# A change to a kernel

A Trainium2 kernel in Tile. Each change is traced through the code before it is run; then its result is given, and at the end why.

## The inputs

From the reference program:

~~~python
D_MODEL = 2048
BATCH = 1
SEQ = 256
DEPTH = 1
HEAD_DIM = 128
H_A = 4
H_B = 6
H_C = 6
N_HEADS = H_A + H_B + H_C
H_SOFT = H_B + H_C
MIX_WIDTH = N_HEADS * HEAD_DIM
N_BRANCH = 3
D_FF = -(-(8 * D_MODEL) // (3 * 256)) * 256
Q_BLOCK = 128
MOBA_BLOCK = 256
MOBA_TOPK = 3
MOBA_Q_CHUNK = 32
DILATIONS = ((128, 1), (512, 4), (2048, 16))
BAND_BLOCK = 128
N_BUCKETS = 32
MAX_DISTANCE = 2048
RMS_EPS = 1e-6
NEG_INF = -1e30
kernel_name = 'hybrid_sb_moba_dilated_block'
_drawn_inputs = setup_inputs
def setup_inputs(seed: int = 0) -> dict:
    key = jax.random.key(seed)
    ks = jax.random.split(key, 11)
    def nrm(k, shape, s):
        return jax.random.normal(k, shape, jnp.float32) * s
    return {
        'x': nrm(ks[0], (BATCH, SEQ, D_MODEL), 1.0),
        'g_mix': 1.0 + nrm(ks[1], (DEPTH, D_MODEL), 0.02),
        'w_in': nrm(ks[2], (DEPTH, D_MODEL, 3 * MIX_WIDTH + N_BRANCH * D_MODEL), D_MODEL ** -0.5),
        'q_gain': 1.0 + nrm(ks[3], (DEPTH, H_SOFT, HEAD_DIM), 0.02),
        'k_gain': 1.0 + nrm(ks[4], (DEPTH, H_SOFT, HEAD_DIM), 0.02),
        'w_branch': nrm(ks[5], (DEPTH, MIX_WIDTH, D_MODEL), (MIX_WIDTH / N_BRANCH) ** -0.5),
        'w_out': nrm(ks[6], (DEPTH, D_MODEL, D_MODEL), D_MODEL ** -0.5),
        'g_ffn': 1.0 + nrm(ks[7], (DEPTH, D_MODEL), 0.02),
        'w_gu': nrm(ks[8], (DEPTH, D_MODEL, 2 * D_FF), D_MODEL ** -0.5),
        'w_down': nrm(ks[9], (DEPTH, D_FF, D_MODEL), D_FF ** -0.5),
        'rel_bias': nrm(ks[10], (N_BUCKETS, H_SOFT), 0.5),
    }
def setup_inputs(seed=0):
    import zlib
    import numpy as np
    out = dict(_drawn_inputs(seed))
    spreads = {}
    factors = {'g_mix': 5.4, 'q_gain': 8.0, 'k_gain': 8.0, 'g_ffn': 4.011}
    for name, (base, spread) in spreads.items():
        noise = np.random.default_rng([zlib.crc32(name.encode()), seed]).standard_normal(out[name].shape)
        drawn = base * np.exp(spread * noise) if base else spread * noise
        out[name] = __import__('jax').numpy.asarray(drawn.astype(out[name].dtype))
    for name, factor in factors.items():
        out[name] = (out[name] * factor).astype(out[name].dtype)
    return out
~~~

## The kernel

This version passes the check below.

~~~python
from contextlib import ExitStack
import numpy as np
import concourse.bass as bass
import concourse.tile as tile
from concourse import mybir
from concourse._compat import with_exitstack
F32 = mybir.dt.float32
F32R = mybir.dt.float32r
AF = mybir.ActivationFunctionType
ALU = mybir.AluOpType
AX = mybir.AxisListType
PSUM = bass.MemoryType.PSUM
DRAM = bass.MemoryType.DRAM
P = 128
D = 2048
S = 256
NT = S // P
KT = D // P
HD = 128
H_A, H_B, H_C = 4, 6, 6
NH = H_A + H_B + H_C
H_SOFT = H_B + H_C
D_FF = 5632
NF = D_FF // P
NB = 512
EPS = 1e-6
SCALE = HD ** -0.5
N_BUCKETS = 32
MAX_DISTANCE = 2048
NEG = -1e30
NDIST = 3 * P - 1
PAR_AT = (0, KT, 2 * KT, 2 * KT + H_SOFT, 2 * KT + 2 * H_SOFT)
NPAR = PAR_AT[-1]
def distance_tables():
    d = 2 * P - 1 - np.arange(NDIST)
    exact = N_BUCKETS // 2
    df = np.maximum(d, 1).astype(np.float32)
    large = exact + (
        np.log(df / np.float32(exact)) / np.float32(np.log(MAX_DISTANCE / exact)) * np.float32(N_BUCKETS - exact)
    ).astype(np.int32)
    bucket = np.where(d < exact, np.maximum(d, 0), np.minimum(large, N_BUCKETS - 1))
    onehot = ((bucket[None, :] == np.arange(N_BUCKETS)[:, None]) & (d >= 0)[None, :]).astype(np.float32)
    count = (d <= P).astype(np.int64) + (d % 4 == 0) + (d % 16 == 0)
    causal = np.where(d >= 0, 0.0, NEG)
    dilated = np.where((d >= 0) & (count > 0), np.log(np.maximum(count, 1)), NEG)
    extra = np.concatenate([np.tile(causal, (H_B, 1)), np.tile(dilated, (H_C, 1))])
    return onehot, extra.astype(np.float32)
@with_exitstack
def hybrid_block(ctx: ExitStack, tc: tile.TileContext, x, w_in, w_branch, w_out, w_gu, w_down, rel_bias, xT, gains,
                 onehot, extra, out):
    nc = tc.nc
    x, out = x[0], out[0]
    w_in, w_branch, w_out, w_gu, w_down = (w[0] for w in (w_in, w_branch, w_out, w_gu, w_down))
    consts = ctx.enter_context(tc.tile_pool(name="consts", bufs=1))
    small = ctx.enter_context(tc.tile_pool(name="small", bufs=2))
    acc = ctx.enter_context(tc.tile_pool(name="acc", bufs=2, space=PSUM))
    tr = ctx.enter_context(tc.tile_pool(name="tr", bufs=2, space=PSUM))
    pat = ExitStack()
    att = pat.enter_context(tc.tile_pool(name="att", bufs=1, space=PSUM))
    dram = ctx.enter_context(tc.tile_pool(name="dram", bufs=1, space=DRAM))
    consts.tile([P, 344], F32, name="fill")
    par = consts.tile([P, NPAR], F32, name="par")
    nc.scalar.dma_start(par, gains)
    g1, g2, q_gain, k_gain = (par[:, a:b] for a, b in zip(PAR_AT, PAR_AT[1:]))
    ident = consts.tile([P, P], F32, name="ident")
    nc.gpsimd.memset(ident, 0.0)
    tc.keep_in_program_order(nc.gpsimd.affine_select(out=ident, in_=ident, compare_op=ALU.not_equal, fill=1.0, base=0,
                                                     pattern=[[-1, P]], channel_multiplier=1))
    def pool(stack, name, side, bufs=1):
        return stack.enter_context(tc.tile_pool(name=name, bufs=bufs, side=side, reuse_waits="tile"))
    h2_stack, ph1, pm, pgx = ExitStack(), ExitStack(), ExitStack(), ExitStack()
    LINE = 512
    pool(ctx, "rim", "right").tile([P, (LINE - 32) // 4], F32, name="rim")
    wpool = pool(ctx, "wpool", "right", 5)
    scratch = pool(ctx, "scratch", "right", 12)
    gx = pool(pgx, "gx", "right", 2)
    def half_kb(dt=F32):
        return scratch.tile([P, NB], dt, name="sc")
    turn = ["ps", "qs"]
    def banks():
        turn.reverse()
        return [acc.tile([P, NB], F32, name=turn[1]) for _ in range(2)]
    def fetch(dst, src):
        tc.keep_in_program_order(nc.sync.dma_start(dst, src))
    def split(hi, lo, src, pin=False):
        for op in nc.scalar.copy(hi, src), nc.vector.tensor_sub(lo, src, hi.bitcast(F32)):
            if pin:
                tc.keep_in_program_order(op)
    def raw_weights(w, row0, c, col0):
        raw = wpool.tile([P, 2, NB], F32, name="w_raw", bufs=4)
        src = w[row0 + c * P: row0 + (c + 2) * P, col0: col0 + NB].rearrange("(k p) n -> p k n", p=P)
        return raw, nc.sync.dma_start(raw, src)
    def weights(w, row0, k0, nk, col0):
        for c in range(k0, nk, 2):
            raw = raw_weights(w, row0, c, col0)[0]
            hi = wpool.tile([P, 2, NB], F32R, name="w_hi")
            lo = wpool.tile([P, 2, NB], F32R, name="w_lo")
            split(hi, lo, raw)
            for k in range(2):
                yield c + k, hi[:, k, :], lo[:, k, :]
    stages, slow_stages = [], []
    def advance(queue):
        while queue:
            try:
                next(queue[0])
                return
            except StopIteration:
                queue.pop(0)
    def finish_stages(queue):
        while queue:
            advance(queue)
    def project(acts, k0, w, row0, nk, col0, ps=None, done=0, last=1):
        ps = ps or banks()
        held = []
        for k, w_hi, w_lo in weights(w, row0, done, nk, col0):
            if k:
                advance(stages)
            if k % 2 == 0 and k:
                advance(slow_stages)
            held.append((k, w_hi, w_lo))
            if k < nk - last or k == nk - 1:
                for t in range(NT):
                    for kk, hi, lo in held:
                        product(ps[t], *acts.plain(t, k0 + kk), hi, lo, kk == 0, kk == nk - 1)
                held = []
        return ps
    def product(ps, ah, al, wh, wl, start=False, stop=False):
        how = dict(skip_group_check=True)
        nc.tensor.matmul(ps, ah, wh, start=start, stop=False, **how)
        nc.tensor.matmul(ps, ah, wl, start=False, stop=False, **how)
        nc.tensor.matmul(ps, al, wh, start=False, stop=stop, **how)
    def rsqrt_mean(dst, ss, n, cols):
        v = small.tile([P, cols], F32, name=f"rs_v{cols}")
        nc.vector.tensor_scalar(v, ss, 1.0 / n, EPS, op0=ALU.mult, op1=ALU.add)
        y = small.tile([P, cols], F32, name=f"rs_y{cols}")
        nc.scalar.activation(y, v, AF.Ln)
        nc.scalar.activation(y, y, AF.Exp, scale=-0.5)
        t = small.tile([P, cols], F32, name=f"rs_t{cols}")
        for it in range(2):
            nc.vector.tensor_mul(t, y, y)
            nc.vector.tensor_mul(t, t, v)
            nc.vector.tensor_scalar(t, t, -0.5, 1.5, op0=ALU.mult, op1=ALU.add)
            nc.vector.tensor_mul(dst if it else y, y, t)
    def transpose4(src):
        pt = tr.tile([P, 4, P], F32, name="tr")
        for i in range(4):
            nc.tensor.transpose(pt[:, i, :], src[:, i * P:(i + 1) * P], ident)
        return pt
    class Columns:
        def __init__(self, pl, name, nk):
            self.hi, self.lo = (pl.tile([P, nk, S], F32R, name=f"{name}_{n}") for n in ("hi", "lo"))
        def put(self, c, t, src):
            k, q = slice(4 * c, 4 * c + 4), slice(t * P, (t + 1) * P)
            split(self.hi[:, k, q], self.lo[:, k, q], src)
        def plain(self, t, k):
            return self.hi[:, k, t * P:(t + 1) * P], self.lo[:, k, t * P:(t + 1) * P]
    def sums(t0, t1, pin=False):
        a11, a12, a21, a22 = (a[:, 2 * kh:2 * kh + 2, :] for a in (t0, t1) for kh in range(2))
        first = nc.vector.tensor_sub(a22, a21, a22)
        if pin:
            tc.keep_in_program_order(first)
        nc.vector.tensor_sub(a21, a11, a21)
        nc.vector.tensor_sub(a11, a22, a11)
        nc.vector.tensor_add(a12, a12, a11)
    SUM_AT = {3: (1, 0), 5: (1, 1), 6: (0, 0), 7: (0, 1)}
    class Sums:
        def __init__(self, pl, name, wc, alloc=True):
            self.wc, self.name, self.s = wc, name, {}
            if alloc:
                for c in wc:
                    self.place(pl, c)
        def place(self, pl, c):
            self.s[c] = [pl.tile([P, 4, S], F32R, name=f"{self.name}_s{n}{c}") for n in ("hi", "lo")]
        def put_sums(self, c, t0, t1, whole=None):
            sums(t0, t1)
            if whole is not None:
                split(*self.s[c], whole)
            else:
                for t, a in enumerate((t0, t1)):
                    split(*[x[:, :, t * P:(t + 1) * P] for x in self.s[c]], a)
        def form(self, f, c, j):
            if f in SUM_AT:
                kh, t = SUM_AT[f]
                return [x[:, 2 * kh + j, t * P:(t + 1) * P] for x in self.s[c]]
            return self.plain(*{1: (0, 4 * c + j), 2: (0, 4 * c + 2 + j), 4: (1, 4 * c + 2 + j)}[f])
    class Chunks(Sums):
        def __init__(self, pl, name, n, wc, alloc=True):
            super().__init__(pl, name, wc, False)
            self.t = {}
            if alloc:
                for c in range(n):
                    self.place(pl, c)
        def place(self, pl, c):
            if c in self.wc:
                super().place(pl, c)
                self.t[c] = [[pl.tile(sh, F32R, name=f"{self.name}_{t}{n}{c}") for n in ("hi", "lo")]
                             for t, sh in enumerate(([P, 4, P], [P, 2, P]))]
            else:
                self.t[c] = [pl.tile([P, 4, S], F32R, name=f"{self.name}_{n}{c}") for n in ("hi", "lo")]
        def put(self, c, t, src, pin=False):
            if c in self.wc:
                split(*self.t[c][t], src[:, 2:4] if t else src, pin)
            else:
                split(*[x[:, :, t * P:(t + 1) * P] for x in self.t[c]], src, pin)
        def plain(self, t, k):
            c, i = k // 4, k % 4
            if c in self.wc:
                return [x[:, i - 2 if t else i] for x in self.t[c][t]]
            return [x[:, i, t * P:(t + 1) * P] for x in self.t[c]]
    class Both(Sums):
        def __init__(self, pl, cols, wc):
            super().__init__(pl, "b", wc)
            self.plain = cols.plain
    WC = (0, 1)
    def load(w, k, col0, pl=None):
        raw = pl.tile([P, 2, NB], F32, name="g_raw", bufs=6 if pl is gx else 4) if pl else wpool.tile([P, 2, NB], F32, name="w_raw", bufs=4)
        (nc.sync.dma_start if w is w_down else fetch)(raw, w[k * P:(k + 2) * P, col0:col0 + NB].rearrange("(k p) n -> p k n", p=P))
        return raw
    def parts(src):
        hi = wpool.tile([P, 2, NB], F32R, name="w_hi")
        lo = wpool.tile([P, 2, NB], F32R, name="w_lo")
        split(hi, lo, src)
        advance(stages)
        split_count[0] += 1
        if split_count[0] % 2:
            advance(slow_stages)
        for step in at_split.pop(split_count[0], ()):
            step()
        return hi, lo
    split_count = [0]
    at_split = {}
    def snapshot(ps):
        sb = half_kb()
        nc.scalar.copy(sb, ps)
        return sb
    def add_into(dsts, srcs):
        for d, a in zip(dsts, srcs):
            tc.keep_in_program_order(nc.vector.tensor_add(d, d, a))
    def quarter(acts, w, kh, col0):
        return [load(w, 4 * c + 2 * kh, col0, gx) for c in acts.wc]
    def begin_pair(acts, w, colA, colB):
        b11, b12 = (quarter(acts, w, 0, col0) for col0 in (colA, colB))
        p11 = [parts(b) for b in b11]
        u = [gx.tile([P, 2, NB], F32, name="u") for _ in acts.wc]
        for a, b, d in zip(b11, b12, u):
            nc.vector.tensor_add(d, a, b)
        b21 = quarter(acts, w, 1, colA)
        return p11, b12, u, b21, [parts(b) for b in b21]
    def project_pair(acts, w, colA, colB, begun=None, nxt=None):
        cols = (colA, colB)
        X, Y = banks()
        Z, V = others()
        def form(ps, f, srcs, start, stop, split=False):
            for i, c in enumerate(acts.wc):
                wh, wl = srcs[i] if split else parts(srcs[i])
                for j in range(2):
                    product(ps, *acts.form(f, c, j), wh[:, j], wl[:, j], start and i + j == 0,
                            stop and i + j == len(acts.wc))
        def rest(n, k, p0, p1, start=False, stop=False, raw=None):
            wh, wl = parts(raw or load(w, k, cols[n]))
            for t, ps in ((1, p1), (0, p0)):
                for j in range(2):
                    product(ps, *acts.plain(t, k + j), wh[:, j], wl[:, j], bool(start and t == 1 and j == 0), stop and j == 1)
        ks = [k for c in range(KT // 4) if c not in acts.wc for k in (4 * c, 4 * c + 2)]
        p11, b12, u, b21, p21 = begun or begin_pair(acts, w, colA, colB)
        form(X, 1, p11, True, True, True)
        s1 = snapshot(X)
        form(Y, 2, p21, True, False, True)
        form(Z, 5, u, True, True)
        z5 = snapshot(Z)
        first = [load(w, k, cols[1]) for k in ks[:2]]
        b22 = quarter(acts, w, 1, colB)
        rest(1, ks[0], Z, V, start=True, raw=first[0])
        rest(1, ks[1], Z, V, raw=first[1])
        add_into(u, b22)
        form(X, 6, u, False, True)
        x2 = snapshot(X)
        rest(1, ks[2], Z, V)
        add_into(b12, b22)
        form(X, 7, b12, False, True)
        x3 = snapshot(X)
        rest(1, ks[3], Z, V, stop=True)
        nc.vector.tensor_sub(z5, z5, x3)
        c22 = half_kb()
        nc.vector.tensor_add(c22, V, z5)
        form(Z, 3, b22, False, True)
        c12 = half_kb()
        nc.vector.tensor_sub(c12, Z, x2)
        for k in ks[:2]:
            rest(0, k, Y, X)
        add_into(u, b21)
        form(X, 4, u, False, False)
        for k in ks[2:]:
            rest(0, k, Y, X, stop=k == ks[-1])
        ahead = begin_pair(*nxt) if nxt else None
        c11 = half_kb()
        nc.vector.tensor_add(c11, Y, s1)
        return (c11, X, c12, c22), ahead
    def idle(n):
        nothing = tr.tile([P, NB], F32, name="tr")
        for _ in range(n):
            tc.keep_in_program_order(nc.tensor.matmul(nothing, zeros[:, :P], zeros, start=True, stop=True))
    x1 = dram.tile([NT, P, D], F32, name="x1")
    p1 = pool(ph1, "p1", "left")
    o_raw = p1.tile([P, NH, S], F32, name="o_raw")
    h = Columns(p1, "h", KT)
    hs = Both(p1, h, WC)
    pa = pool(pat, "pa", "left", 2)
    zeros = half_kb(F32R)
    nc.vector.memset(zeros.bitcast(F32), 0.0)
    def load_x(c, queue):
        xc = [half_kb() for _ in range(NT)]
        for t in range(NT):
            queue(xc[t], x[t * P:(t + 1) * P, c * NB:(c + 1) * NB])
        return xc
    def squares(xc, dst, c):
        for t in range(NT):
            nc.scalar.activation(half_kb(), xc[t], AF.Square, accum_out=dst[:, t, c:c + 1])
    ss1 = small.tile([P, NT, 4], F32, name="ss1", bufs=1)
    rstd = small.tile([P, NT], F32, name="rstd", bufs=1)
    gq = consts.tile([P, H_SOFT], F32, name="gq")
    V0 = 2 * NH * HD
    FIRST = 8
    raws, his, los = ([wpool.tile([P, 2, NB], dt, name=f"w_{n}", bufs=bufs) for _ in range(FIRST // 2)]
                      for n, dt, bufs in (("raw", F32, 4), ("hi", F32R, 5), ("lo", F32R, 5)))
    RAW, W_HI, W_LO = ([t[k // 2][:, k % 2] for k in range(FIRST)] for t in (raws, his, los))
    x_raw = o_raw
    def fetch_x(k, n):
        fetch(x_raw[:, k:k + n, :], xT[:, k:k + n, :])
    nc.scalar.preload_act_table_set("natural_log_exp_and_others")
    for k in range(FIRST):
        fetch_x(k, 1)
        fetch(RAW[k], w_in[k * P:(k + 1) * P, V0:V0 + NB])
    fetch_x(FIRST, 4)
    idle(7)
    def x_high(k):
        nc.scalar.activation(h.hi[:, k, :], x_raw[:, k, :], AF.Copy, scale=g1[:, k:k + 1])
    def x_low(k):
        nc.vector.scalar_tensor_tensor(h.lo[:, k, :], x_raw[:, k, :], g1[:, k:k + 1], h.hi[:, k, :].bitcast(F32),
                                       op0=ALU.mult, op1=ALU.subtract)
    ps0 = banks()
    how = dict(skip_group_check=True, stop=False)
    with tc.manual_schedule(engines={mybir.EngineType.PE, mybir.EngineType.DVE, mybir.EngineType.Activation}):
        for k in range(FIRST):
            x_high(k)
            nc.scalar.copy(W_HI[k], RAW[k])
            x_low(k)
            nc.vector.tensor_sub(W_LO[k], RAW[k], W_HI[k].bitcast(F32))
            for lo, w in ((0, W_HI), (1, W_HI), (0, W_LO)):
                for t in range(NT):
                    nc.tensor.matmul(ps0[t], h.plain(t, k)[lo], w[k], start=k + lo == 0 and w is W_HI, **how)
    def rest_of_x():
        fetch_x(FIRST + 4, 4)
        for k in range(FIRST, KT):
            x_high(k)
            x_low(k)
            yield
    def first_norm():
        rows = []
        for c in range(4):
            rows.append(load_x(c, fetch))
            yield
            if c:
                squares(rows[c - 1], ss1, c - 1)
            yield
        squares(rows[3], ss1, 3)
        yield
        sst = small.tile([P, NT], F32, name="sst", bufs=1)
        nc.vector.tensor_reduce(sst, ss1, op=ALU.add, axis=AX.X)
        rsqrt_mean(rstd, sst, D, NT)
        yield
    def sums_of_h():
        for _ in range(2):
            yield
        for c in WC:
            chunk = x_raw[:, 4 * c:4 * c + 4, :]
            tc.keep_in_program_order(nc.vector.tensor_mul(chunk, chunk, g1[:, 4 * c:4 * c + 4, None].to_broadcast([P, 4, S])))
            yield
            sums(*(chunk[:, :, t * P:(t + 1) * P] for t in range(NT)), True)
            yield
            split(*hs.s[c], chunk)
            yield
    stages.append(rest_of_x())
    slow_stages.append(sums_of_h())
    before = pa.tile([P, P], F32, name="before", bufs=1)
    nc.gpsimd.memset(before, 1.0)
    nc.gpsimd.affine_select(out=before, in_=before, compare_op=ALU.is_gt, fill=0.0, base=0,
                            pattern=[[1, P]], channel_multiplier=-1)
    neg_after = pa.tile([P, P], F32, name="neg_after", bufs=1)
    nc.gpsimd.memset(neg_after, -1.0)
    nc.gpsimd.affine_select(out=neg_after, in_=neg_after, compare_op=ALU.is_gt, fill=0.0, base=0,
                            pattern=[[-1, P]], channel_multiplier=1)
    neg_ones = pa.tile([P, P], F32, name="neg_ones", bufs=1)
    nc.gpsimd.memset(neg_ones, -1.0)
    vec = dram.tile([H_SOFT, NDIST], F32, name="vec")
    def parameters():
        nc.vector.tensor_mul(gq, q_gain, k_gain)
        nc.vector.tensor_scalar(gq, gq, SCALE, None, op0=ALU.mult)
        yield
        oh_sb, ex_sb, rb_sb = (half_kb() for _ in range(3))
        nc.gpsimd.dma_start(oh_sb[:N_BUCKETS, :NDIST], onehot)
        nc.gpsimd.dma_start(ex_sb[:H_SOFT, :NDIST], extra)
        nc.gpsimd.dma_start(rb_sb[:N_BUCKETS, :H_SOFT], rel_bias)
        yield
        yield
        pb = tr.tile([P, 4 * P], F32, name="tr")
        nc.tensor.matmul(pb[:H_SOFT, :NDIST], rb_sb[:N_BUCKETS, :H_SOFT], oh_sb[:N_BUCKETS, :NDIST], start=True, stop=True)
        nc.vector.tensor_add(ex_sb[:H_SOFT, :NDIST], ex_sb[:H_SOFT, :NDIST], pb[:H_SOFT, :NDIST])
        nc.gpsimd.dma_start(vec, ex_sb[:H_SOFT, :NDIST])
        yield
    stages.append(parameters())
    def backwards(a):
        return a[..., ::-1]
    W0, W1 = 2 * S, 2 * P
    def diag_blocks(a):
        return (a[:, 0:W0].rearrange("p (h q) -> p h q", h=2)[:, :, 0:P],
                a[:, W0:W0 + W1].rearrange("p (h q) -> p h q", h=2))
    def finish(h0, po):
        nc.scalar.copy(o_raw[:, h0:h0 + 2, :], po)
    def stick_breaking(hl, qT, kT, v):
        z = att.tile([P, 2 * NB], F32, name="att")
        for i in range(2):
            nc.tensor.matmul(z[:, i * S:(i + 1) * S], kT[:, hl + i, 0:P], qT[:, hl + i, :], start=True, stop=True)
        for i in range(2):
            nc.tensor.matmul(z[:, W0 + i * P:W0 + (i + 1) * P], kT[:, hl + i, P:S], qT[:, hl + i, P:S],
                             start=True, stop=True)
        n = W0 + W1
        l = pa.tile([P, n], F32, name="p", bufs=1)
        nc.scalar.activation(l, z[:, :n], AF.Abs)
        nc.scalar.activation(l, l, AF.Exp, scale=-1.0)
        nc.scalar.activation(l, l, AF.Ln, bias=1.0)
        sp = pa.tile([P, n], F32, name="pT", bufs=1)
        nc.vector.scalar_tensor_tensor(sp, z[:, :n], 0.0, l, op0=ALU.max, op1=ALU.add)
        lb = l
        nc.vector.scalar_tensor_tensor(lb, z[:, :n], 0.0, l, op0=ALU.min, op1=ALU.subtract)
        mask = before[:, None, :].to_broadcast([P, 2, P])
        for blk in diag_blocks(sp):
            nc.vector.tensor_mul(blk, blk, mask)
        yield
        yield
        yield
        c = att.tile([P, 2 * NB], F32, name="att")
        nc.tensor.matmul(c[:, 0:W0], neg_after, sp[:, 0:W0], start=True, stop=False)
        for i in range(2):
            nc.tensor.matmul(c[:, i * S + P:(i + 1) * S], neg_ones, sp[:, W0 + i * P:W0 + (i + 1) * P],
                             start=False, stop=i == 1)
        nc.tensor.matmul(c[:, W0:n], neg_after, sp[:, W0:n], start=True, stop=True)
        nc.vector.tensor_add(lb, lb, c[:, :n])
        nc.scalar.activation(lb, lb, AF.Exp)
        for blk in diag_blocks(lb):
            nc.vector.tensor_mul(blk, blk, mask)
        yield
        yield
        po = tr.tile([P, 2, S], F32, name="tr")
        for i in range(2):
            cols = slice((hl + i) * HD, (hl + i + 1) * HD)
            nc.tensor.matmul(po[:, i, :], v[:, 0, cols], lb[:, i * S:(i + 1) * S], start=True, stop=False)
            nc.tensor.matmul(po[:, i, P:S], v[:, 1, cols], lb[:, W0 + i * P:W0 + (i + 1) * P],
                             start=False, stop=True)
        finish(hl, po)
    def softmax_pair(h0, hl, qT, kT, v, bias):
        s = att.tile([P, 2 * NB], F32, name="att")
        for i in range(2):
            nc.tensor.matmul(s[:, i * S:(i + 1) * S], qT[:, hl + i, P:S], kT[:, hl + i, :], start=True, stop=True)
        for i in range(2):
            nc.tensor.matmul(s[:, W0 + i * P:W0 + (i + 1) * P], qT[:, hl + i, 0:P], kT[:, hl + i, 0:P],
                             start=True, stop=True)
        n = W0 + W1
        p = pa.tile([P, n], F32, name="p", bufs=1)
        nc.vector.tensor_add(p[:, 0:W0].rearrange("p (h k) -> p h k", h=2),
                             s[:, 0:W0].rearrange("p (h k) -> p h k", h=2), bias)
        nc.vector.tensor_add(p[:, W0:n].rearrange("p (h k) -> p h k", h=2),
                             s[:, W0:n].rearrange("p (h k) -> p h k", h=2), bias[:, :, P:S])
        st = pa.tile([P, 3, 4], F32, name="sm_st")
        nc.vector.tensor_reduce(st[:, 0, 0:2], p[:, 0:W0].rearrange("p (h k) -> p h k", h=2), op=ALU.max,
                                axis=AX.X, negate=True)
        nc.vector.tensor_reduce(st[:, 0, 2:4], p[:, W0:n].rearrange("p (h k) -> p h k", h=2), op=ALU.max,
                                axis=AX.X, negate=True)
        spans = [slice(0, S), slice(S, W0), slice(W0, W0 + P), slice(W0 + P, n)]
        for j, sl in enumerate(spans):
            nc.scalar.activation(p[:, sl], p[:, sl], AF.Exp, bias=st[:, 0, j:j + 1], accum_out=st[:, 1, j:j + 1])
        nc.vector.reciprocal(st[:, 2, :], st[:, 1, :])
        for j, sl in enumerate(spans):
            nc.vector.tensor_scalar(p[:, sl], p[:, sl], st[:, 2, j:j + 1], None, op0=ALU.mult)
        for _ in range(5):
            yield
        pT2 = pa.tile([P, 6 * P], F32, name="pT", bufs=1)
        pTs = [pT2[:, :3 * P], pT2[:, 3 * P:]]
        for i in range(2):
            pt = tr.tile([P, 4 * P], F32, name="tr")
            nc.tensor.transpose(pt[:, 0:P], p[:, W0 + i * P:W0 + (i + 1) * P], ident)
            nc.tensor.transpose(pt[:, P:2 * P], p[:, i * S:i * S + P], ident)
            nc.tensor.transpose(pt[:, 2 * P:3 * P], p[:, i * S + P:(i + 1) * S], ident)
            nc.scalar.copy(pTs[i].rearrange("p (b q) -> p b q", b=3),
                           backwards(pt[:, :3 * P].rearrange("p (b q) -> p b q", b=3)))
            yield
        yield
        po = tr.tile([P, 2, S], F32, name="tr")
        for i in range(2):
            cols = slice((hl + i) * HD, (hl + i + 1) * HD)
            nc.tensor.matmul(po[:, i, :], v[:, 0, cols], pTs[i][:, 0:S], start=True, stop=False)
            nc.tensor.matmul(po[:, i, P:S], v[:, 1, cols], pTs[i][:, S:3 * P], start=False, stop=True)
        finish(h0, po)
    def rows_to_columns(g, sbs, dst):
        if g:
            ss = pa.tile([P, 4 * NT * 2], F32, name="ss", bufs=1)
            for i, sb in enumerate(sbs):
                junk = half_kb()
                for hd in range(4):
                    cols = slice(hd * HD, (hd + 1) * HD)
                    nc.scalar.activation(junk[:, cols], sb[:, cols], AF.Square,
                                         accum_out=ss[:, 4 * i + hd:4 * i + hd + 1])
                yield
            rr = pa.tile([P, 4 * NT * 2], F32, name="rr", bufs=1)
            rsqrt_mean(rr, ss, HD, 4 * NT * 2)
            yield
        for i, sb in enumerate(sbs):
            if g:
                sb3 = sb.rearrange("p (h d) -> p h d", h=4)
                nc.vector.tensor_mul(sb3, sb3, rr[:, 4 * i:4 * i + 4, None].to_broadcast([P, 4, HD]))
            yield
            j, t = divmod(i, NT)
            pt = transpose4(sb)
            d = dst[j][:, :, t * P:(t + 1) * P]
            if j:
                nc.scalar.copy(d, pt)
            elif g:
                hs = 4 * g - H_A
                nc.vector.tensor_mul(d, backwards(pt), gq[:, hs:hs + 4, None].to_broadcast([P, 4, P]))
            else:
                nc.scalar.activation(d, pt, AF.Copy, scale=SCALE)
        yield
    def attention(g, qT, kT, v):
        biases = []
        if g:
            for hl in (0, 2):
                bias = pa.tile([P, 2, S], F32, name="bias")
                nc.gpsimd.dma_start(bias, bass.AP(tensor=vec.tensor, offset=vec.offset + (4 * g - H_A + hl) * NDIST,
                                                  ap=[[1, P], [NDIST, 2], [1, S]]))
                biases.append(bias)
        for hl in (0, 2):
            if g:
                yield from softmax_pair(4 * g + hl, hl, qT, kT, v, biases[hl // 2])
            else:
                yield from stick_breaking(hl, qT, kT, v)
            yield
    gate_mem = dram.tile([3, 4, NT, P, NB], F32, name="gate_mem")
    def keep_gate(c, b, srcs):
        for t in range(NT):
            gt = half_kb()
            nc.scalar.activation(gt, srcs[t], AF.Sigmoid, scale=rstd[:, t:t + 1])
            nc.gpsimd.dma_start(gate_mem[b, c, t], gt)
    heads = {}
    def keep_v(g, ps):
        if g:
            finish_stages(slow_stages)
        heads["v", g] = v = pa.tile([P, NT, NB], F32, name="v", bufs=1)
        def scaled():
            for t in range(NT):
                nc.scalar.activation(v[:, t, :], ps[t], AF.Copy, scale=rstd[:, t:t + 1])
            yield
        if g:
            finish_stages([scaled()])
            slow_stages.append(attention(g, *heads["qk", g], v))
        else:
            stages.extend((first_norm(), scaled()))
    def keep_qk(g, q0, q1, k0, k1):
        sbs = []
        for t, (src, own) in enumerate(((q0, True), (q1, False), (k0, True), (k1, True))):
            sb = src if own else half_kb()
            nc.scalar.activation(sb, src, AF.Copy, scale=rstd[:, t % NT:t % NT + 1])
            sbs.append(sb)
        heads["qk", g] = qkT = [pa.tile([P, 4, S], F32, name=f"{n}T") for n in "qk"]
        if g:
            stages.append(rows_to_columns(g, sbs, qkT))
        else:
            slow_stages.append(rows_to_columns(g, sbs, qkT))
            slow_stages.append(attention(g, *qkT, heads["v", g]))
    chunks = [(c, b) for c in range(4) for b in range(3)]
    units = [("v", 0), ("gate", chunks[0]), ("qk", 0), ("qk", 1), ("v", 1), ("qk", 2), ("v", 2), ("qk", 3), ("v", 3)]
    units += [("gate", chunks[1])] + [("gates", chunks[i:i + 2]) for i in range(2, len(chunks), 2)]
    def gate_col(c, b):
        return 3 * NH * HD + b * D + c * NB
    def pair_of(kind, what):
        if kind == "qk":
            return hs, w_in, what * NB, NH * HD + what * NB
        if kind == "gates":
            return hs, w_in, gate_col(*what[0]), gate_col(*what[1])
    def in_turn():
        turn.reverse()
        return [acc.tile([P, NB], F32, name=turn[1]) for _ in range(2)]
    def beside():
        return [acc2.tile([P, NB], F32, name=n) for n in "zv"]
    def split_o(k):
        split(o.hi[:, k:k + 4, :], o.lo[:, k:k + 4, :], o_raw[:, k:k + 4, :], True)
    others = in_turn
    ahead = None
    for (kind, what), after in zip(units, units[1:] + [(None, None)]):
        if kind == "gates" and what[0] == chunks[4]:
            finish_stages(slow_stages)
            pat.close()
            acc2 = ctx.enter_context(tc.tile_pool(name="acc2", bufs=1, space=PSUM))
            others = beside
            o = Columns(pool(ph1, "o", "left"), "o", NH)
            for i in range(NH // 4):
                at_split[split_count[0] + 22 * i + 14] = [lambda k=4 * i: split_o(k)]
        nxt = pair_of(*after)
        if kind in ("qk", "gates"):
            ps, ahead = project_pair(*pair_of(kind, what), ahead, nxt)
            if others is in_turn:
                turn.reverse()
        else:
            ps = project(h, 0, w_in, 0, KT, V0 + what * NB if kind == "v" else gate_col(*what),
                         *((ps0, FIRST) if (kind, what) == ("v", 0) else ()))
            ahead = begin_pair(*nxt) if nxt else None
        finish_stages(stages)
        if kind == "v":
            keep_v(what, ps)
        elif kind == "qk":
            keep_qk(what, *ps)
        elif kind == "gate":
            keep_gate(*what, ps)
        else:
            keep_gate(*what[0], ps[:2])
            keep_gate(*what[1], ps[2:])
    pgx.close()
    tc.keep_in_program_order(nc.scalar.preload_act_table_set("natural_log_exp_and_others"))
    m = Columns(pool(pm, "pm", "right"), "m", KT)
    def to_m(c, srcs):
        for t in range(NT):
            m.put(c, t, transpose4(srcs[t]))
            yield
    for c in range(4):
        ms = [half_kb() for _ in range(NT)]
        for b, (k0, nk) in enumerate(((0, H_A), (H_A, H_B), (H_A + H_B, H_C))):
            gt = [half_kb() for _ in range(NT)]
            for t in range(NT):
                nc.gpsimd.dma_start(gt[t], gate_mem[b, c, t])
            ps = project(o, k0, w_branch, k0 * P, nk, c * NB)
            for t in range(NT):
                if b == 0:
                    nc.vector.tensor_mul(ms[t], ps[t], gt[t])
                else:
                    nc.vector.tensor_mul(gt[t], ps[t], gt[t])
                    nc.vector.tensor_add(ms[t], ms[t], gt[t])
        stages.append(to_m(c, ms))
    finish_stages(stages)
    ph1.close()
    pe = pool(ctx, "pe", "left")
    h2 = Chunks(pool(h2_stack, "h2p", "left"), "h", KT // 4, WC)
    def next_h(c, xc):
        hs = []
        for t in range(NT):
            pt = transpose4(xc[t])
            hs.append(half_kb().rearrange("p (k q) -> p k q", k=4))
            nc.vector.tensor_mul(hs[t], pt, g2[:, 4 * c:4 * c + 4, None].to_broadcast([P, 4, P]))
            h2.put(c, t, hs[t])
            yield
        if c in WC:
            h2.put_sums(c, *hs)
            yield
    ss2 = small.tile([P, NT, 4], F32, name="ss2", bufs=1)
    def keep_x1(c, ps, xc):
        for t in range(NT):
            nc.vector.tensor_add(xc[t], ps[t], xc[t])
            nc.gpsimd.dma_start(x1[t, :, c * NB:(c + 1) * NB], xc[t])
        squares(xc, ss2, c)
        stages.append(next_h(c, xc))
    gx = pool(h2_stack, "gx2", "left", 2)
    for c in range(4):
        xc = load_x(c, nc.gpsimd.dma_start)
        ps = project(m, 0, w_out, 0, KT, c * NB)
        if c == 3:
            ahead = begin_pair(h2, w_gu, 0, D_FF)
        keep_x1(c, ps, xc)
    pm.close()
    pr = pool(ctx, "pr", "right")
    gd = pool(ctx, "gd", "right", 4)
    rstd2 = small.tile([P, NT], F32, name="rstd2", bufs=1)
    def second_norm():
        sst2 = small.tile([P, NT], F32, name="sst2", bufs=1)
        nc.vector.tensor_reduce(sst2, ss2, op=ALU.add, axis=AX.X)
        rsqrt_mean(rstd2, sst2, D, NT)
        for _ in range(8):
            yield
        tc.keep_in_program_order(nc.scalar.preload_act_table_set("silu_and_others"))
        yield
    stages.append(second_norm())
    WD = (4, 6, 8)
    ORDER = [0, 1, 2, 4, 3, 6, 5, 8, 7, 9, 10]
    EARLY = 3
    a = Chunks(None, "a", NF // 4, WD, False)
    a_mem = dram.tile([NF // 4, P, 4, S], F32, name="a_mem")
    def to_a(c, srcs):
        for t in range(NT):
            pt = transpose4(srcs[t])
            if c < EARLY:
                a.put(c, t, pt)
            else:
                st = half_kb().rearrange("p (k q) -> p k q", k=4)
                nc.scalar.copy(st, pt)
                nc.gpsimd.dma_start(a_mem[c, :, :, t * P:(t + 1) * P], st)
            yield
    for c in ORDER[:EARLY]:
        a.place(pe, c)
    for c in range(D_FF // NB):
        nxt = (h2, w_gu, (c + 1) * NB, D_FF + (c + 1) * NB) if c + 1 < D_FF // NB else None
        (g0, g1_, u0, u1), ahead = project_pair(h2, w_gu, c * NB, D_FF + c * NB, ahead, nxt)
        sg = [half_kb() for _ in range(NT)]
        for t, (g, u) in enumerate(((g0, u0), (g1_, u1))):
            nc.scalar.activation(sg[t], g, AF.Silu, scale=rstd2[:, t:t + 1])
            nc.vector.scalar_tensor_tensor(sg[t], u, rstd2[:, t:t + 1], sg[t], op0=ALU.mult, op1=ALU.mult)
        stages.append(to_a(c, sg))
    def take_a(pl, c):
        a.place(pl, c)
        raw = pr.tile([P, 4, S], F32, name="a_raw", bufs=2)
        nc.gpsimd.dma_start(raw, a_mem[c])
        if c in WD:
            t0, t1 = (raw[:, :, t * P:(t + 1) * P] for t in range(NT))
            a.put(c, 0, t0)
            a.put(c, 1, t1)
            a.put_sums(c, t0, t1, raw)
        else:
            split(*a.t[c], raw)
    h2_stack.close()
    pd = pool(ctx, "pd", "left")
    def take_rest():
        for c in ORDER[EARLY:]:
            take_a(pd, c)
            yield
            yield
    stages.append(take_rest())
    def down_pair(c0, mine, spare, queues):
        own = dict(zip(((0, 0), (1, 0), (0, 1), (1, 1)), mine()))
        begun = set()
        xc = {}
        for t in range(NT):
            for n in range(2):
                xc[t, n] = half_kb()
                nc.gpsimd.dma_start(xc[t, n], x1[t, :, c0 + n * NB:c0 + (n + 1) * NB])
        def into(ps, lhs, wh, wl, last=False):
            for j in range(2):
                product(ps, *lhs(j), wh[:, j], wl[:, j], id(ps) not in begun, last and j == 1)
                begun.add(id(ps))
        def rest(c, n, kh, last=False):
            k = 4 * c + 2 * kh
            wh, wl = parts(load(w_down, k, c0 + n * NB))
            for t in range(NT):
                into(own[t, n], lambda j: a.plain(t, k + j), wh, wl, last)
        def form(ps, f, c, src, last=False):
            wh, wl = parts(src)
            into(ps, lambda j: a.form(f, c, j), wh, wl, last)
        def seven(c, f1, f5, f6, f7, last):
            def quarter(kh, n):
                return load(w_down, 4 * c + 2 * kh, c0 + n * NB, gd)
            b11 = quarter(0, 0)
            form(f1, 1, c, b11, last)
            yield
            b12 = quarter(0, 1)
            u = gd.tile([P, 2, NB], F32, name="u", bufs=1)
            tc.keep_in_program_order(nc.vector.tensor_add(u, b11, b12))
            form(f5, 5, c, u, last)
            yield
            b22 = quarter(1, 1)
            nc.vector.tensor_add(u, u, b22)
            form(f6, 6, c, u, last)
            yield
            nc.vector.tensor_add(b12, b12, b22)
            form(f7, 7, c, b12, last)
            yield
            form(own[0, 1], 3, c, b22)
            yield
            b21 = quarter(1, 0)
            form(own[0, 0], 2, c, b21)
            yield
            nc.vector.tensor_add(u, u, b21)
            form(own[1, 0], 4, c, u)
            yield
        def combine(f1, f5, f6, f7):
            s1 = snapshot(f1)
            nc.vector.tensor_add(xc[0, 0], xc[0, 0], s1)
            nc.vector.tensor_add(s1, f6, s1)
            s3 = half_kb()
            nc.vector.tensor_add(s3, f7, s1)
            s5 = snapshot(f5)
            yield
            nc.vector.tensor_add(xc[1, 0], xc[1, 0], s3)
            nc.vector.tensor_sub(s1, s5, s1)
            nc.vector.tensor_add(xc[0, 1], xc[0, 1], s1)
            nc.vector.tensor_sub(s3, s5, s3)
            nc.vector.tensor_add(xc[1, 1], xc[1, 1], s3)
            yield
        def by_sevens():
            f = spare()
            for c in WD:
                yield from seven(c, *f, c == WD[-1])
            yield from combine(*f)
        sevens = by_sevens()
        plain = [(c, n, kh) for c in ORDER if c not in WD for kh in range(2) for n in range(2)]
        for i, at in enumerate(plain[:-4]):
            rest(*at)
            if i >= 6:
                next(sevens, None)
        for _ in sevens:
            pass
        for n in range(2):
            for kh in range(2):
                rest(plain[-1][0], n, kh, kh == 1)
            for t in range(NT):
                for half in range(2):
                    n0 = half * (NB // 2)
                    cols = slice(n0, n0 + NB // 2)
                    y = xc[t, n]
                    nc.vector.tensor_add(y[:, cols], own[t, n][:, cols], y[:, cols])
                    queues[half].dma_start(
                        out[t * P:(t + 1) * P, c0 + n * NB + n0:c0 + n * NB + n0 + NB // 2], y[:, cols])
    def in_acc():
        return banks() + banks()
    def elsewhere():
        return [acc2.tile([P, NB], F32, name=n) for n in "zv"] + [tr.tile([P, NB], F32, name="tr") for _ in range(2)]
    down_pair(0, in_acc, elsewhere, (nc.scalar, nc.gpsimd))
    down_pair(2 * NB, elsewhere, in_acc, (nc.scalar, nc.sync))
_INS = ["x", "w_in", "w_branch", "w_out", "w_gu", "w_down", "rel_bias"]
def kernel(**inputs):
    import concourse.bacc as bacc
    from concourse.bass_utils import run_bass_kernel_spmd
    nc = bacc.Bacc("TRN2", target_bir_lowering=False, num_devices=1, dynamic_dma_scratch_size=4096)
    given = {name: np.ascontiguousarray(inputs[name]) for name in _INS}
    given["xT"] = np.ascontiguousarray(inputs["x"][0].reshape(S, KT, P).transpose(2, 1, 0))
    given["gains"] = np.ascontiguousarray(np.concatenate(
        [np.reshape(inputs[name], (-1, P)) for name in ("g_mix", "g_ffn", "q_gain", "k_gain")]).T)
    given["onehot"], given["extra"] = distance_tables()
    arrays, args = {}, []
    for name, a in given.items():
        arrays[f"in_{name}"] = a
        args.append(nc.dram_tensor(f"in_{name}", a.shape, mybir.dt.from_np(a.dtype), kind="ExternalInput").ap())
    args.append(nc.dram_tensor("out_0", (1, S, D), F32, kind="ExternalOutput").ap())
    with tile.TileContext(nc, schedule_with_timeline_sim=True) as tc:
        hybrid_block(tc, *args)
    r = run_bass_kernel_spmd(nc, [arrays], core_ids=[0])
    return r.results[0]["out_0"]
~~~

## The check

Each version is built for the chip and then run in the instruction-level simulator with its race detector on. The run must end, and the outputs must be finite and agree with the reference within bounds. A version can fail by a data race, a semaphore race, a deadlock, NaN or inf, wrong values, a read of memory that it has not written, or a refusal by the build. The simulator fills memory that was never written with NaN and refuses most reads of bytes that still belong to an earlier tile. Tile gives a tile its slot at its first write; tiles of one tag take their slots in the order in which the code first writes them, while other ready work may be reordered; a deadlock over slots is found when the kernel is built.

## Change 1, to the kernel above

~~~diff
--- before.py
+++ after.py
@@ -6,6 +6,7 @@
 from concourse._compat import with_exitstack
 F32 = mybir.dt.float32
 F32R = mybir.dt.float32r
+U16 = mybir.dt.uint16
 AF = mybir.ActivationFunctionType
 ALU = mybir.AluOpType
 AX = mybir.AxisListType
@@ -90,12 +91,21 @@
         raw = wpool.tile([P, 2, NB], F32, name="w_raw", bufs=4)
         src = w[row0 + c * P: row0 + (c + 2) * P, col0: col0 + NB].rearrange("(k p) n -> p k n", p=P)
         return raw, nc.sync.dma_start(raw, src)
+    split_count = [0]
+    at_split = {}
+    def after_split():
+        split_count[0] += 1
+        for step in at_split.pop(split_count[0], ()):
+            step()
+    def behind(n, step, *args):
+        at_split.setdefault(n, []).append(lambda: step(*args))
     def weights(w, row0, k0, nk, col0):
         for c in range(k0, nk, 2):
             raw = raw_weights(w, row0, c, col0)[0]
             hi = wpool.tile([P, 2, NB], F32R, name="w_hi")
             lo = wpool.tile([P, 2, NB], F32R, name="w_lo")
             split(hi, lo, raw)
+            after_split()
             for k in range(2):
                 yield c + k, hi[:, k, :], lo[:, k, :]
     stages, slow_stages = [], []
@@ -149,9 +159,9 @@
     class Columns:
         def __init__(self, pl, name, nk):
             self.hi, self.lo = (pl.tile([P, nk, S], F32R, name=f"{name}_{n}") for n in ("hi", "lo"))
-        def put(self, c, t, src):
+        def put(self, c, t, src, pin=False):
             k, q = slice(4 * c, 4 * c + 4), slice(t * P, (t + 1) * P)
-            split(self.hi[:, k, q], self.lo[:, k, q], src)
+            split(self.hi[:, k, q], self.lo[:, k, q], src, pin)
         def plain(self, t, k):
             return self.hi[:, k, t * P:(t + 1) * P], self.lo[:, k, t * P:(t + 1) * P]
     def sums(t0, t1, pin=False):
@@ -221,14 +231,12 @@
         lo = wpool.tile([P, 2, NB], F32R, name="w_lo")
         split(hi, lo, src)
         advance(stages)
-        split_count[0] += 1
-        if split_count[0] % 2:
+        in_pairs[0] += 1
+        if in_pairs[0] % 2:
             advance(slow_stages)
-        for step in at_split.pop(split_count[0], ()):
-            step()
+        after_split()
         return hi, lo
-    split_count = [0]
-    at_split = {}
+    in_pairs = [0]
     def snapshot(ps):
         sb = half_kb()
         nc.scalar.copy(sb, ps)
@@ -603,7 +611,7 @@
             others = beside
             o = Columns(pool(ph1, "o", "left"), "o", NH)
             for i in range(NH // 4):
-                at_split[split_count[0] + 22 * i + 14] = [lambda k=4 * i: split_o(k)]
+                at_split[split_count[0] + 22 * i + 12] = [lambda k=4 * i: split_o(k)]
         nxt = pair_of(*after)
         if kind in ("qk", "gates"):
             ps, ahead = project_pair(*pair_of(kind, what), ahead, nxt)
@@ -623,13 +631,26 @@
         else:
             keep_gate(*what[0], ps[:2])
             keep_gate(*what[1], ps[2:])
+    def turn_out(src, room):
+        halves = scratch.tile([P, 2, NB], U16, name="sc")
+        tc.keep_in_program_order(nc.scalar.copy(halves, src.bitcast(U16).rearrange("p (n b) -> p b n", b=2)))
+        turned = room[:, :NB].bitcast(U16).rearrange("p (k q) -> p k q", k=8)
+        tc.keep_in_program_order(nc.scalar.dma_start_transpose(turned, halves.rearrange("p b n -> p (b n)")))
+    def turn_in(room):
+        words = room[:, NB:]
+        turned = room[:, :NB].bitcast(U16).rearrange("p (b k q) -> p b k q", b=2, k=4)
+        tc.keep_in_program_order(nc.scalar.copy(words.bitcast(U16).rearrange("p (k q b) -> p b k q", b=2, k=4), turned))
+        return words.rearrange("p (k q) -> p k q", k=4)
     pgx.close()
     tc.keep_in_program_order(nc.scalar.preload_act_table_set("natural_log_exp_and_others"))
     m = Columns(pool(pm, "pm", "right"), "m", KT)
     def to_m(c, srcs):
+        n = split_count[0]
         for t in range(NT):
-            m.put(c, t, transpose4(srcs[t]))
-            yield
+            k = 4 * (2 * (c % 2) + t)
+            room = o_raw[:, k:k + 4, :].rearrange("p k q -> p (k q)")
+            behind(n + (4, 5)[t], turn_out, srcs[t], room)
+            behind(n + (7, 8)[t], lambda t, room: m.put(c, t, turn_in(room), True), t, room)
     for c in range(4):
         ms = [half_kb() for _ in range(NT)]
         for b, (k0, nk) in enumerate(((0, H_A), (H_A, H_B), (H_A + H_B, H_C))):
@@ -643,33 +664,41 @@
                 else:
                     nc.vector.tensor_mul(gt[t], ps[t], gt[t])
                     nc.vector.tensor_add(ms[t], ms[t], gt[t])
-        stages.append(to_m(c, ms))
-    finish_stages(stages)
-    ph1.close()
-    pe = pool(ctx, "pe", "left")
-    h2 = Chunks(pool(h2_stack, "h2p", "left"), "h", KT // 4, WC)
+        to_m(c, ms)
+    def into_h(c, t, room):
+        words = turn_in(room)
+        nc.vector.tensor_mul(words, words, g2[:, 4 * c:4 * c + 4, None].to_broadcast([P, 4, P]))
+        h2.put(c, t, words)
     def next_h(c, xc):
-        hs = []
+        n = split_count[0]
+        rooms = [part.rearrange("p k q -> p (k q)").bitcast(F32) for part in a.t[ORDER[c % EARLY]]]
+        out_at, in_at = ((4, 5), (7, 8)) if c < 3 else ((1, 2), (7, 8))
         for t in range(NT):
-            pt = transpose4(xc[t])
-            hs.append(half_kb().rearrange("p (k q) -> p k q", k=4))
-            nc.vector.tensor_mul(hs[t], pt, g2[:, 4 * c:4 * c + 4, None].to_broadcast([P, 4, P]))
-            h2.put(c, t, hs[t])
-            yield
+            behind(n + out_at[t], turn_out, xc[t], rooms[t])
+            behind(n + in_at[t], into_h, c, t, rooms[t])
         if c in WC:
-            h2.put_sums(c, *hs)
-            yield
+            behind(n + in_at[1] + 1, lambda: h2.put_sums(c, *[r[:, NB:].rearrange("p (k q) -> p k q", k=4) for r in rooms]))
     ss2 = small.tile([P, NT, 4], F32, name="ss2", bufs=1)
     def keep_x1(c, ps, xc):
         for t in range(NT):
             nc.vector.tensor_add(xc[t], ps[t], xc[t])
             nc.gpsimd.dma_start(x1[t, :, c * NB:(c + 1) * NB], xc[t])
         squares(xc, ss2, c)
-        stages.append(next_h(c, xc))
-    gx = pool(h2_stack, "gx2", "left", 2)
+        next_h(c, xc)
     for c in range(4):
         xc = load_x(c, nc.gpsimd.dma_start)
         ps = project(m, 0, w_out, 0, KT, c * NB)
+        if c == 0:
+            ph1.close()
+        pe = pool(ctx, "pe", "left")
+        WD = (4, 6, 8)
+        ORDER = [0, 1, 2, 4, 3, 6, 5, 8, 7, 9, 10]
+        EARLY, LATE = 3, 9
+        a = Chunks(None, "a", NF // 4, WD, False)
+        for c in ORDER[:EARLY]:
+            a.place(pe, c)
+        h2 = Chunks(pool(h2_stack, "h2p", "left"), "h", KT // 4, WC)
+        gx = pool(h2_stack, "gx2", "left", 2)
         if c == 3:
             ahead = begin_pair(h2, w_gu, 0, D_FF)
         keep_x1(c, ps, xc)
@@ -686,23 +715,26 @@
         tc.keep_in_program_order(nc.scalar.preload_act_table_set("silu_and_others"))
         yield
     stages.append(second_norm())
-    WD = (4, 6, 8)
-    ORDER = [0, 1, 2, 4, 3, 6, 5, 8, 7, 9, 10]
-    EARLY = 3
-    a = Chunks(None, "a", NF // 4, WD, False)
     a_mem = dram.tile([NF // 4, P, 4, S], F32, name="a_mem")
-    def to_a(c, srcs):
+    PAIR = 22
+    def room_of_a():
+        return pr.tile([P, 4, S], F32, name="a_raw", bufs=2).rearrange("p k q -> p (k q)")
+    def out_of_rows(src, rooms):
+        rooms.append(room_of_a())
+        turn_out(src, rooms[-1])
+    def into_a(c, t, rooms):
+        words = turn_in(rooms[t])
+        if c < EARLY:
+            behind(split_count[0] + (7, 10)[t], a.put, c, t, words, True)
+        elif c < LATE:
+            nc.gpsimd.dma_start(a_mem[c, :, :, t * P:(t + 1) * P], words)
+        else:
+            a.put(c, t, words, True)
+    def to_a(c, srcs, out_at, in_at):
+        n, rooms = split_count[0], []
         for t in range(NT):
-            pt = transpose4(srcs[t])
-            if c < EARLY:
-                a.put(c, t, pt)
-            else:
-                st = half_kb().rearrange("p (k q) -> p k q", k=4)
-                nc.scalar.copy(st, pt)
-                nc.gpsimd.dma_start(a_mem[c, :, :, t * P:(t + 1) * P], st)
-            yield
-    for c in ORDER[:EARLY]:
-        a.place(pe, c)
+            behind(n + out_at[t], out_of_rows, srcs[t], rooms)
+            behind(n + in_at[t], into_a, c, t, rooms)
     for c in range(D_FF // NB):
         nxt = (h2, w_gu, (c + 1) * NB, D_FF + (c + 1) * NB) if c + 1 < D_FF // NB else None
         (g0, g1_, u0, u1), ahead = project_pair(h2, w_gu, c * NB, D_FF + c * NB, ahead, nxt)
@@ -710,7 +742,10 @@
         for t, (g, u) in enumerate(((g0, u0), (g1_, u1))):
             nc.scalar.activation(sg[t], g, AF.Silu, scale=rstd2[:, t:t + 1])
             nc.vector.scalar_tensor_tensor(sg[t], u, rstd2[:, t:t + 1], sg[t], op0=ALU.mult, op1=ALU.mult)
-        stages.append(to_a(c, sg))
+        if c + 1 < D_FF // NB:
+            to_a(c, sg, (14, 18), (PAIR + 3, PAIR + 7))
+        else:
+            to_a(c, sg, (2, 4), (8, 10))
     def take_a(pl, c):
         a.place(pl, c)
         raw = pr.tile([P, 4, S], F32, name="a_raw", bufs=2)
@@ -724,8 +759,11 @@
             split(*a.t[c], raw)
     h2_stack.close()
     pd = pool(ctx, "pd", "left")
+    for c in ORDER:
+        if c >= LATE:
+            a.place(pd, c)
     def take_rest():
-        for c in ORDER[EARLY:]:
+        for c in ORDER[EARLY:-2]:
             take_a(pd, c)
             yield
             yield
~~~

### Trace

1. Hunks in order.
- `U16` is added.
- `split_count` and `at_split` move up, `after_split` and `behind` are new; `weights` now counts its splits.
- `Columns.put` gains `pin`.
- `parts` paces `slow_stages` by `in_pairs` and calls `after_split`.
- `split_o` offset goes from 14 to 12.
- `turn_out` and `turn_in` are new: a U16 `sc` tile, a DMA transpose on the ACT queue, a 4 KiB `room`.
- `to_m` uses rooms in `o_raw`, scheduled at n+4, 5, 7, 8.
- `into_h` and `next_h` use rooms in `a.t[...]`.
- The `w_out` loop now holds `ph1.close()`, the pools `pe`, `h2p`, `gx2`, and `a`, `h2`.
- `to_a` uses `a_raw` rooms in `pr`.
- Chunks 9 and 10 are placed in `pd`; `take_rest` runs `ORDER[3:-2]`.

2. `split_o` timing. One pair makes 4 splits in `begin_pair`, 5 forms × 2 = 10, and 8 in `rest`: 22, equal to `PAIR`. From `chunks[4]` there are four pairs; the first has its 4 begun already and the last has no `nxt`, so 84 splits follow. The steps fire at +12, +34, +56, +78, all within 84, so `o` is complete before `w_branch`.

3. `turn_out` and `turn_in` shapes. `halves` is [128, 2, 512] U16 = 2 KiB, the size of the `sc` tag. `room` is 1024 words: `room[:, :NB]` takes the 2 KiB transposed halves as [128, 8, 128], and `room[:, NB:]` takes the rejoined words. U16 values stay below 2^24, so the ScalarE copies in fp32 are exact. The Trainium skill's page "DMA: Bandwidth & Descriptors" asks for an HWDGE queue, an SBUF destination and a 2-byte dtype, naming bf16 and fp16. ACT and SBUF meet the first two; whether uint16 is accepted the Trainium skill does not say. All transposes come from ACT, so there is one stream.

4. `to_m` rooms. k = 4·(2·(c%2)+t) gives 0, 4 for c = 0, 2 and 8, 12 for c = 1, 3. `o_raw` was last read by `split_o`. Each c makes 2+3+3 = 8 splits, so the steps of chunk c fire during chunk c+1. Chunk 0's room is read at n+8, before chunk 2 rewrites it 12 splits later.

5. Is `m` chunk 3 written before `w_out` reads it? `to_m(3)` takes n just before `project(m, 0, w_out, ...)`. Split n+1 serves k = 0, 1, so n+7 serves k = 12, 13 and n+8 serves k = 14, 15. At n+7 `m.put(3, 0, ...)` writes columns 0:128 of k = 12..15. With `last=1`, k = 12 satisfies `k < nk - last`, so `for t in range(NT)` issues the product for t = 1, reading `m.hi[:, 12, 128:256]`. That range is written by `m.put(3, 1, ...)` at n+8, later in program order. This is a read of unwritten bytes at run time.

6. Indentation in the `w_out` loop. Only `ph1.close()` sits under `if c == 0:`. The lines from `pe = pool(ctx, "pe", "left")` to `gx = pool(h2_stack, "gx2", "left", 2)` are at loop level and run on all four trips. Each trip opens a new `pe` on `ctx` and a new `h2p` and `gx2` on `h2_stack`. `h2_stack.close()` comes after the `w_gu` loop and `ctx` closes at the end, so all twelve pools are open together.

7. Size per trip, per partition. `pe`: 3 chunks × hi, lo × [4, 256] fp32 = 3 × 8 = 24 KiB. `h2p`: chunks 0, 1 have sums 8 KiB and plain parts 2×2 + 2×1 = 6 KiB, so 28 KiB; chunks 2, 3 have 8 KiB each, 16 KiB; total 44 KiB. `pe` and `h2p` of one trip are 68 KiB. The right side holds `wpool` 4×4 + 5×4 + 5×4 = 56 KiB, `scratch` 12×2 = 24 KiB, `m` 2×16 = 32 KiB and `rim`: just over 112 KiB.
- Trip 0: 68 + 112 = 180 KiB.
- Trip 1: 136 + 112 = 248 KiB.
- Trip 3: `pe` and `h2p` alone are 272 KiB, all on the left.
The Trainium skill's page "SBUF — State Buffer" gives 224 KiB per partition, less the DMA scratch. Trip 1 is 24 KiB over even the full figure.

8. Do tiles that are never written escape the count? Many of these are never written. A slot is given at first write, but the kernel declares `fill` and `rim`, never touches them, and sizes `rim` as `(LINE - 32) // 4`; these serve only as padding, which works only when a declared tile adds to its pool's size. The allocator's lines are not printed; on the kernel's own use the duplicates occupy space. The pools also interleave on the left as `pe`, `h2p`, `gx2`, `pe`, ..., so `h2_stack.close()` releases pools lying under later open `pe` pools, with repeated names; the Trainium skill does not say whether that is allowed.

9. The loop variable. `for c in ORDER[:EARLY]: a.place(pe, c)` rebinds `c`, leaving c = 2 on every trip. `load_x` and `project` run before it with the right c. After it, `if c == 3` is never true, so `ahead` keeps the `None` from the last gates unit and `project_pair` calls `begin_pair` itself. `keep_x1(2, ...)` runs four times:
- `x1` gets only columns 1024:1536, four times over; `down_pair` reads the rest unwritten.
- `ss2[:, :, c]` is written for c = 2 alone; `second_norm` reduces over all four columns.
- `into_h(2, ...)` writes chunk 2 only, into whichever `h2` is bound when the step fires; `put_sums` never runs since 2 is not in `WC`.

10. First `w_gu` pair. `form(X, 1, p11, ...)` reads `h2.plain(0, 0)`, that is `h2.t[0][0]` of the fourth `h2`. No instruction writes it, nor `h2.s[0]`, `h2.s[1]`, `h2.t[1]`, `h2.t[3]`. A tile with readers and no writer never gets a slot, which the build meets before any run.

11. `to_a`, briefly. `a_raw` has 2 slots; rooms of chunk c are taken at n+14, n+18 and read at n+25, n+29; the next chunk takes its rooms at n+36, n+40. For c < 3, `a.put` runs at n+32 and n+39, ahead of the rewrites at n+36 and n+40, so the slots suffice. Chunk 9's `into_a` fires at n+25, after `pd` has placed it. `ORDER[3:-2]` covers exactly the chunks 3..8 stored in `a_mem`.

12. Weighing. The repeated pools of steps 6 to 8 are certain on every schedule and act at build time: 248 KiB by the second trip, at least 272 KiB on one side by the fourth, with an interleaved release order and writerless tiles besides. The unwritten reads of steps 5 and 9 are also certain but are met only if the build gets through; step 5 would be first among them. The forecast is a refusal by the build, with an unwritten read as the runner-up.

Verdict before the run: the build refuses it (chance of passing: 1 in 100).

### Result

The version was refused by the build.

~~~text
ValueError: Not enough space for pool "h2p" with 44 kb per partition, max_allocated=0 in MemoryType.SB. There was 12.5 kb per partition left
  Pool allocated at kernel.py:71
  line 877, in kernel: hybrid_block(tc, *args)
~~~

## Trying a fix

Steps 6 and 7 found it: the refused 44 kb is the second trip's `h2p`, with 12.5 kb left. The block must run once, under `c == 0`, without rebinding `c` (step 9). Step 5's late put recurs in `next_h(3)`: split 7 reads both halves.

~~~diff
--- before.py
+++ after.py
@@ -651,5 +651,5 @@
             room = o_raw[:, k:k + 4, :].rearrange("p k q -> p (k q)")
             behind(n + (4, 5)[t], turn_out, srcs[t], room)
-            behind(n + (7, 8)[t], lambda t, room: m.put(c, t, turn_in(room), True), t, room)
+            behind(n + (6, 7)[t], lambda t, room: m.put(c, t, turn_in(room), True), t, room)
     for c in range(4):
         ms = [half_kb() for _ in range(NT)]
@@ -673,5 +673,5 @@
         n = split_count[0]
         rooms = [part.rearrange("p k q -> p (k q)").bitcast(F32) for part in a.t[ORDER[c % EARLY]]]
-        out_at, in_at = ((4, 5), (7, 8)) if c < 3 else ((1, 2), (7, 8))
+        out_at, in_at = ((4, 5), (6, 7)) if c < 3 else ((1, 2), (6, 7))
         for t in range(NT):
             behind(n + out_at[t], turn_out, xc[t], rooms[t])
@@ -691,13 +691,13 @@
         if c == 0:
             ph1.close()
-        pe = pool(ctx, "pe", "left")
-        WD = (4, 6, 8)
-        ORDER = [0, 1, 2, 4, 3, 6, 5, 8, 7, 9, 10]
-        EARLY, LATE = 3, 9
-        a = Chunks(None, "a", NF // 4, WD, False)
-        for c in ORDER[:EARLY]:
-            a.place(pe, c)
-        h2 = Chunks(pool(h2_stack, "h2p", "left"), "h", KT // 4, WC)
-        gx = pool(h2_stack, "gx2", "left", 2)
+            pe = pool(ctx, "pe", "left")
+            WD = (4, 6, 8)
+            ORDER = [0, 1, 2, 4, 3, 6, 5, 8, 7, 9, 10]
+            EARLY, LATE = 3, 9
+            a = Chunks(None, "a", NF // 4, WD, False)
+            for early in ORDER[:EARLY]:
+                a.place(pe, early)
+            h2 = Chunks(pool(h2_stack, "h2p", "left"), "h", KT // 4, WC)
+            gx = pool(h2_stack, "gx2", "left", 2)
         if c == 3:
             ahead = begin_pair(h2, w_gu, 0, D_FF)
@@ -744,5 +744,5 @@
             nc.vector.scalar_tensor_tensor(sg[t], u, rstd2[:, t:t + 1], sg[t], op0=ALU.mult, op1=ALU.mult)
         if c + 1 < D_FF // NB:
-            to_a(c, sg, (14, 18), (PAIR + 3, PAIR + 7))
+            to_a(c, sg, (14, 18), (PAIR + 3, PAIR + 7) if c < LATE else (PAIR - 3, PAIR - 2))
         else:
             to_a(c, sg, (2, 4), (8, 10))
~~~

One set of pools takes 24 + 44 + 32 kb on the left, as before the change. Puts at splits 6 and 7 precede both chunk-3 reads. The last pair has only 18 splits, so chunk 9's rooms, read at 7 and 11 of `down_pair`, would block chunk 10's pinned `turn_out` at 2 over two `a_raw` slots; reading them at 1 and 2 cures that. The untried uint16 transpose and other slot orders remain risks. Chance of passing: 71 in 100.

The patched version was refused by the build.

~~~text
DOES NOT COMPILE: [INTERNAL_ERROR] [NCC_INLA001] Unhandled exception with message: === BIR verification failed ===
Reason: Instruction output is consumed by FP32r matmult I-10107 but is not rounded to FP32r
Instruction: I-5748
Opcode: DmaTransposeAnt
Instruction Source: (DmaTransposeAnt: I-5748)Source Kernel "kernel:"File "kernel.py",line 638
Output index: 0
Argument AP:
Access Pattern: [[2048,128],[128,8],[1,128]]
Offset: 0
Memory Location: {a_hi0_5644}@SB<0,7168>(128x4096)#Internal DebugInfo: <a_hi0_5644||[128, 4, 256]>
[cut]
~~~

### A second try, on top of the first

The first fault is gone: the pools fit, and a fault that it hid now shows. The message names the `DmaTransposeAnt` of line 638 writing `a_hi0`, a `[128, 4, 256]` tile that FP32r matmult I-10107 consumes; the rest is cut. The change's line `rooms = [... for part in a.t[ORDER[c % EARLY]]]` lends the F32R tiles of chunks 0 to 2 as raw rooms. A bitcast changes the view, not the tile, and `turn_out` writes unrounded halves there, as `turn_in` does after it. `next_h` needs room in tiles that no FP32r product reads. A pair of new 4 KiB rooms is too much: 12.5 kb was left, and `gx2` takes 8 kb more than `h` alone (32 kb, against 24 kb for a second `pe`). The `sc` tiles hold 2 KiB, enough for the turned halves, and for the words in a second tile. The rooms in `o_raw` and `a_raw` are F32 tiles outside the products.

~~~diff
--- before.py
+++ after.py
@@ -637,6 +637,6 @@
         turned = room[:, :NB].bitcast(U16).rearrange("p (k q) -> p k q", k=8)
         tc.keep_in_program_order(nc.scalar.dma_start_transpose(turned, halves.rearrange("p b n -> p (b n)")))
-    def turn_in(room):
-        words = room[:, NB:]
+    def turn_in(room, words=None):
+        words = room[:, NB:] if words is None else words
         turned = room[:, :NB].bitcast(U16).rearrange("p (b k q) -> p b k q", b=2, k=4)
         tc.keep_in_program_order(nc.scalar.copy(words.bitcast(U16).rearrange("p (k q b) -> p b k q", b=2, k=4), turned))
@@ -666,17 +666,21 @@
                     nc.vector.tensor_add(ms[t], ms[t], gt[t])
         to_m(c, ms)
-    def into_h(c, t, room):
-        words = turn_in(room)
+    def out_of_x(src, rooms):
+        rooms.append(half_kb())
+        turn_out(src, rooms[-1])
+    def into_h(c, t, rooms, hs):
+        words = turn_in(rooms[t], half_kb())
+        hs.append(words)
         nc.vector.tensor_mul(words, words, g2[:, 4 * c:4 * c + 4, None].to_broadcast([P, 4, P]))
         h2.put(c, t, words)
     def next_h(c, xc):
         n = split_count[0]
-        rooms = [part.rearrange("p k q -> p (k q)").bitcast(F32) for part in a.t[ORDER[c % EARLY]]]
+        rooms, hs = [], []
         out_at, in_at = ((4, 5), (6, 7)) if c < 3 else ((1, 2), (6, 7))
         for t in range(NT):
-            behind(n + out_at[t], turn_out, xc[t], rooms[t])
-            behind(n + in_at[t], into_h, c, t, rooms[t])
+            behind(n + out_at[t], out_of_x, xc[t], rooms)
+            behind(n + in_at[t], into_h, c, t, rooms, hs)
         if c in WC:
-            behind(n + in_at[1] + 1, lambda: h2.put_sums(c, *[r[:, NB:].rearrange("p (k q) -> p k q", k=4) for r in rooms]))
+            behind(n + in_at[1] + 1, lambda: h2.put_sums(c, *hs))
     ss2 = small.tile([P, NT, 4], F32, name="ss2", bufs=1)
     def keep_x1(c, ps, xc):
~~~

`a_hi0` and its fellows are then written only by `split`, which rounds. No pool grows. Counted generously, two rows of `xc`, two of the next, two rooms, two words and two `halves` make 10 of the 12 `sc` slots, and every slot wait looks back in program order. `put_sums` at split 8 still finds both words. What stays open is what the cut message hides and the values of the uint16 transposes, which no run has yet reached. Chance of passing: 77 in 100.

The patched version passed the check.

The run confirms the patched version as a whole in the simulator; it was not run on a chip. The patch cures both refusals. It leaves one split less between a transpose and its read in `to_m` and `next_h`, and six and nine less for the two rooms of chunk 9, and it gives up the rooms in `a.t`. No run tested the earlier puts or chunk 9's new offsets alone, so the predicted blocking stays unproven. "8 kb more than `h` alone" is false: the 8 is 32 against a second `pe`'s 24. The count of 10 `sc` tiles is not generous either: it leaves out the two that `squares` writes and the snapshots of the first `w_gu` pair.

## Why change 1 failed

The rule comes from the first message: a pool must fit in what the open pools leave. Before the change `pe`, `h2p` and `gx2` were each opened once, outside any loop, and an unwritten tile still counts towards its pool.

The second message gives another rule: an output that the build counts as consumed by an FP32r matmult must be rounded to FP32r by the instruction that writes it, and writing through a `U16` view did not exempt the DMA transpose. By the code, `a.put` overwrites the halves in `a_hi0` before any product reads that tile, and the build still refused. Not every write through another view is refused: `nc.vector.memset(zeros.bitcast(F32), 0.0)` fills an F32R tile that matmuls read, and that version passes. Before the change `transpose4` went through PSUM and only `split` wrote the tiles of `a`.

On a chip. The build refuses this version, so no program exists and nothing reaches a chip.

The trace in hindsight. Steps 6 and 7 decided it. Step 8 rested on unprinted allocator lines; the first message settles that declared, unwritten tiles take space. Its doubt over the release order stays open, and step 10's claim about writerless tiles at build was a guess, never reached.

Step 4, "rewrites it 12 splits later", is false: each room is read at n+7 or n+8 and rewritten at n+20 or n+21, 13 later.

Step 11, "the next chunk takes its rooms at n+36, n+40", is false for chunk 9: chunk 10 asks at n+20 and n+22, while both `a_raw` slots are read only at n+25 and n+29, so "the slots suffice" does not extend to the last two chunks. No run tested those offsets.

Step 1 named the rooms in `a.t[...]`, but no step asked what else reads those F32R tiles, which the second message turned on. Step 5's late put has a twin in `next_h(3)` that no step named. Step 3 left open whether uint16 is accepted; the patched version passed with it.

To carry over. When pool creation is moved into a Python loop under a first-trip guard, check the indentation of every moved line and sum SBUF for each trip that reopens a pool before its stack closes. Check also that a moved inner `for` does not rebind the outer loop's variable, and that a tile borrowed as scratch is not one that FP32r products read, unless what is written there is rounded.
